# A change to a kernel

A Trainium2 kernel in raw Bass. Each change is traced through the code before it is run; then its result is given, and at the end why.

## The inputs

From the reference program:

~~~python
D_MODEL = 1024
BATCH = 1
SEQ = 256
DEPTH = 1
DEC_BATCH = 8
DEC_SEQ = 4
PAST_LEN = 2048
PAGE_SIZE = 128
D_MIX = D_MODEL
D_ATTN = D_MIX // 2
D_SSM = D_MIX - D_ATTN
HEAD_DIM = 64
N_HEADS = D_ATTN // HEAD_DIM
N_KV_HEADS = 2
GQA_GROUP = N_HEADS // N_KV_HEADS
WINDOW = 128
SSM_GROUP = 16
N_SSM_GROUPS = D_SSM // SSM_GROUP
SSM_STATE = 64
N_EXPERTS = 32
TOP_K = 4
D_FF = D_MODEL
SWIGLU_LIMIT = 7.0
SWIGLU_ALPHA = 1.702
MOE_BLOCK = 128
RMS_EPS = 1e-6
NEG_INF = -1e30
D_KV = N_KV_HEADS * HEAD_DIM
D_IN_PROJ = D_ATTN + 2 * D_KV + D_SSM
kernel_name = 'hymba_swa_sink_s5_moe_step'
~~~

The reference program's inputs, by name, type and shape:

~~~text
x_prompt: float32 [1, 256, 1024]
x_sample: float32 [8, 4, 1024]
cache_k: float32 [1, 8, 128, 2, 64]
cache_v: float32 [1, 8, 128, 2, 64]
state_ssm_re: float32 [1, 8, 32, 64]
state_ssm_im: float32 [1, 8, 32, 64]
norm_mix_g: float32 [1, 1024]
w_in: float32 [1, 1024, 1280]
q_norm_g: float32 [1, 64]
k_norm_g: float32 [1, 64]
attn_sinks: float32 [1, 8]
ssm_lambda_re: float32 [1, 32, 64]
ssm_lambda_im: float32 [1, 32, 64]
ssm_b_re: float32 [1, 32, 64, 16]
ssm_b_im: float32 [1, 32, 64, 16]
ssm_c_re: float32 [1, 32, 16, 64]
ssm_c_im: float32 [1, 32, 16, 64]
ssm_d: float32 [1, 32, 16]
ssm_log_dt: float32 [1, 32]
w_glu: float32 [1, 512, 1024]
b_glu: float32 [1, 1024]
attn_out_norm_g: float32 [1, 512]
ssm_out_norm_g: float32 [1, 512]
w_out: float32 [1, 1024, 1024]
norm_ffn_g: float32 [1, 1024]
w_router: float32 [1, 1024, 32]
b_router: float32 [1, 32]
w_gate_up: float32 [1, 32, 1024, 2048]
b_gate_up: float32 [1, 32, 2048]
w_down: float32 [1, 32, 1024, 1024]
b_down: float32 [1, 32, 1024]
~~~

## The kernel

This version passes the check below. Parts that the changes do not touch are left out, as marked.

~~~python
import numpy as np
import concourse.bass as bass
from concourse import mybir
F32 = mybir.dt.float32
I32 = mybir.dt.int32
U32 = mybir.dt.uint32
ALU = mybir.AluOpType
ACT = mybir.ActivationFunctionType
AX = mybir.AxisListType
P = 128
D = 1024
KT = D // P
# ... lines 13 to 17 left out
CT = DS // P
HD = 64
NG, SG, SS = 32, 16, 64
ST = NG * SS // P
# ... lines 22 to 42 left out
L = 4
# ... lines 44 to 48 left out
ROUND_MAGIC = 1.5 * 2.0 ** 23
LOG_EXP_SET = 6
GELU_C = float(np.sqrt(2 / np.pi))
C_GMIX, C_GFFN, C_GQ, C_GK, C_GATT, C_GSSM, C_BA, C_BG, C_D, C_SINK, C_BR = np.cumsum(
    [0, 8, 8, 1, 1, 4, 4, 4, 4, 4, 10]).tolist()
N_COLS = C_BR + NE
def build(nc, a):
    base = nc.sbuf_base
    base += -base % 32
    marks = {"at": base}
    def sb(name, shape, at, dt=F32):
        t = nc.alloc_sbuf_tensor_at(name, [P] + list(shape), dt, offset=base + at)
        return t
    def sz(*shape):
        return int(np.prod(shape)) * 4
    GU, DN = 0, 65536
    REST = 131072
    gu_ring = [sb(f"gu_ring{k}", [2 * D], GU + k * 8192) for k in range(8)]
    dn_ring = [sb(f"dn_ring{k}", [2, D], DN + k * 8192) for k in range(8)]
    w_in = sb("w_in", [10, KT, P], GU)
    s_p0 = sb("s_p0", [8, P], GU)
    s_p1 = sb("s_p1", [8, 2 * P], GU + 4096)
    pT = sb("pT", [42 * P], GU + 16384)
    sq_a = sb("sq_a", [CT, T], GU)
    s_s = sb("s_s", [2, SAMPLE_KEYS], GU + 40960)
    E = sb("E", [2, ST, PC], GU + 49408)
    yT = sb("yT", [CT, T], GU + 49408)
    uN = sb("uN", [CT, L, NC], GU + 49408)
    kT = sb("kT", [T], GU + 57600)
    vT = sb("vT", [T], GU + 58752)
    v_tok = sb("v_tok", [3, P], GU + 59904)
    q_s = sb("q_s", [CT * NSAMP], GU + 61440)
    p_tab = sb("p_tab", [2, ST, 3], GU + 61952)
    e_tab = sb("e_tab", [2, ST, 9], GU + 62464)
    f_tab = sb("f_tab", [2, ST, 8], GU + 63616)
    V = sb("V", [ST, 2, L + 1, 32], DN)
    W1c = sb("W1c", [L, 2, CT, P], DN + 20480)
    Tz = sb("Tz", [ST, P], DN + 20480)
    G_rot = sb("G_rot", [8, 2, NC], DN + 28672)
    a_h0 = sb("a_h0", [ST, 2, NB], DN + 33280)
    d_sel = sb("d_sel", [CT, 32], DN + 34304)
    c_sel = sb("c_sel", [32], DN + 34816)
    W1 = sb("W1", [4, 2, CT, P], DN + 36864)
    w_glu = sb("w_glu", [CT, D], DN + 36864)
    cacheK = sb("cacheK", [NB, WIN], DN + 53248)
    cacheV = sb("cacheV", [NB, P], DN + 57344)
    bT = sb("bT", [2, CT, P], DN + 61440)
    o = REST
    xT = sb("xT", [KT, T], o); o += 9216
    XG = o
    xg = sb("xg", [KT, T], o)
    r_scan = sb("r_scan", [ST, 2, NC], o); o += 9216
    W16 = o; o += 16384
    Hin = r_scan
    w_out = sb("w_out", [CT, D], W16)
# ... lines 104 to 109 stand in the diff
    xsq = sb("xsq", [KT, T], QQ)
    uT = sb("uT", [CT, T], o)
    U4 = sb("U4", [4, CT, NC], o); o += 4608
    WK = o
    p1 = sb("p1", [2, T], o); p2 = sb("p2", [2, T], o + 2304)
    v_rot = sb("v_rot", [2, T], o + 4608)
    g_rot = [sb(f"g_rot{b}", [2, T], o + 6912 + b * 2304) for b in range(2)]
    b_raw = sb("b_raw", [2, CT, P], WK)
    bb_tmp = sb("bb_tmp", [2, CT, P], WK + 4096)
    c1 = sb("c1", [8, 2, PC], WK)
    c2 = sb("c2", [8, 2, PC], WK + 4096)
    w_rot = sb("w_rot", [8, 2, NC], WK + 8192)
    vv = sb("vv", [5, T], WK + 8192)
    t1 = sb("t1", [2, ST, 4], WK + 13952)
    t2 = sb("t2", [2, ST, 4], WK + 14464)
    o += 14976
    ident = sb("ident", [P], o); o += 512
    ones = sb("ones", [P], o); o += 512
    block_ones = sb("block_ones", [P], o); o += 512
    tri = sb("tri", [P], o); o += 512
    scan_pat = sb("scan_pat", [T], o)
    gT_s = sb("gT_s", [T], o); o += 1152
    iota = sb("iota", [P], o); o += 512
    CTB = o
    cT = sb("cT", [2, ST, 32], o)
    mask_p = sb("mask_p", [2 * P], o)
    mask_s = sb("mask_s", [SAMPLE_KEYS], o + 1024); o += 6144
    cols = sb("cols", [N_COLS], o); o += 352
    h0 = sb("h0", [ST, 2, NB], o); o += 1024
    h_last = sb("h_last", [ST, 2, NB + 1], o); o += 1152
    st_mx = sb("st_mx", [24], o); st_neg = sb("st_neg", [18], o + 96)
    st_sum = sb("st_sum", [18], o + 192); st_snk = sb("st_snk", [18], o + 288); o += 384
    mag = sb("mag", [ST], o); o += 64
    mag4 = sb("mag4", [ST], o); o += 64
    a_st = sb("a_st", [2, ST], o); o += 128
    a_four = sb("a_four", [2, ST], o); o += 128
    flag = sb("flag", [8], o, I32); o += 32
    b_gu = sb("b_gu", [NE * 16], o); o += 2048
    goh_s = sb("goh_s", [3, P], o)
    b_dn = sb("b_dn", [NE * KT], o); o += 1024
    w_r = sb("w_r", [KT, NE], o); o += 1024
    assert base + o <= nc.sbuf_usable_end, (base + o, nc.sbuf_usable_end)
    par = sb("par", [3, NPAR], W16)
    par_t = [sb(f"par_t{k}", [NPAR], W16 + 3 * sz(NPAR) + k * sz(NPAR)) for k in range(11)]
    x2sq = sb("x2sq", [4, T], WK)
    lgT = sb("lgT", [T], WK + 9600)
    sumT = sb("sumT", [T], WK + 10752)
    fold = sb("fold", [NE], WK + 13952)
    o = W16
    x_tok = [sb(f"x_tok{t}", [D], o + 4096 * t) for t in range(3)]; o += 12288
    gath = sb("gath", [HALF], o); o += 2048
    xe = sb("xe", [4, 2, SLOTS], o); o += 2048
    ye = sb("ye", [HALF], o); o += 2048
    th = sb("th", [4, 2, SLOTS], o); o += 2048
    hT = sb("hT", [4, 2, SLOTS], o); o += 2048
# ... lines 165 to 214 left out
    banks = nc.alloc_psum_tensor("banks", [P, 8 * 512], F32)
    pb = [banks[:, 512 * k:512 * k + 512] for k in range(8)]
# ... lines 217 to 219 left out
    def S(name):
        if name not in sems:
            sems[name] = nc.alloc_semaphore(name)
        return sems[name]
    x_in = [S(f"x_in{h}") for h in range(2)]
    for n in ("par_in cols_in b_in ones_in const_in c_in mask_in cache_in wglu_in wout_in "
# ... lines 226 to 228 left out
              "par_dve par_act w1c_ready v_zero_ready v_power bt_turned bt_ready tz_zero k_ready kd_ready tz_ready "
# ... lines 230 to 251 left out
        order[who] += 1
        ins.then_inc(S(who + "_order"), 1)
        eng.wait_ge(S(who + "_order"), order[who])
    def col(k, n=P):
        return cols[0:n, k:k + 1]
    def wide(ap, axis, n):
        shape = list(ap.shape)
        return ap.unsqueeze(axis).to_broadcast(shape[:axis] + [n] + shape[axis:])
    SCORES = [("p0", 0, 0), ("p0", 1, 0), ("p1", 0, 0), ("p1", 0, 1), ("p1", 1, 0), ("p1", 1, 1),
              ("s", 0, 0), ("s", 0, 1), ("n", 0, 0), ("s", 1, 0), ("s", 1, 1), ("n", 1, 0)]
    TURNS = [("p0", 0, 0), ("p0", 1, 0), ("p1", 0, 0), ("p1", 0, 1), ("p1", 1, 0), ("p1", 1, 1),
             ("s", 0, 0), ("s", 0, 1), ("n", 0, 0), ("s", 1, 0), ("s", 1, 1), ("n", 1, 0)]
    PT_AT, at = [], 0
    for kind, _, _ in TURNS:
        PT_AT.append(at)
        at += 1 if kind == "n" else 4
    assert at == 42
    def load_gu(sp, x, k):
        sp.dma_start(gu_ring[k][:], a["w_gu"][bass.ds(x, 1), k].rearrange("o p f -> (o p) f")).then_inc(gu_in[k], 16)
    def load_dn(sp, x, c, j):
        k = 4 * j + c
        sp.dma_start(dn_ring[k][:], a["w_dn"][bass.ds(x, 1), c].rearrange("o p k f -> (o p) k f")).then_inc(dn_in[k], 16)
    def first_gu(sp, slots):
        for k in slots:
            sp.dma_start(gu_ring[k][:], a["w_gu"][0, k]).then_inc(gu_in[k], 16)
    def first_dn(sp, j):
        for c in range(4):
            sp.dma_start(dn_ring[4 * j + c][:], a["w_dn"][j, c]).then_inc(dn_in[4 * j + c], 16)
    def load_others(sp):
        regs = [sp.alloc_register(f"sp_at{k}") for k in range(3)]
        def expert_at(k, p):
            sp.reg_load(regs[k], ord_e[0:1, p:p + 1] if isinstance(p, int) else ord_e[0:1, bass.ds(p, 1)])
            return sp.snap(regs[k], min_val=0, max_val=NE - 1)
        def gu(x, p_before):
            for k in range(8):
                sp.wait_ge(S("gu_used"), p_before * 8 + (k + 1))
                load_gu(sp, x, k)
        sp.wait_ge(S("order_ready"), 1)
        def dn(x, p_before, j):
            for c in range(4):
                sp.wait_ge(S("dn_used"), p_before * 4 + (c + 1))
                load_dn(sp, x, c, j)
        with sp.Fori(0, PAIRS - 2) as i:
            x = [expert_at(k, i * 2 + (k + 1)) for k in range(3)]
            gu(x[0], i * 2)
            dn(x[1], i * 2, 0)
            gu(x[1], i * 2 + 1)
            dn(x[2], i * 2 + 1, 1)
        x = [expert_at(k, NE - 3 + k) for k in range(3)]
        gu(x[0], NE - 4)
        dn(x[1], NE - 4, 0)
        gu(x[1], NE - 3)
        gu(x[2], NE - 2)
        dn(x[2], NE - 3, 1)
    def vsq(c):
# ... lines 307 to 316 stand in the diff
            S("y_ready"), 1)
    def gelu_tmp(c):
        return qT[:, c]
    def gelu_square(act, c):
        if c == 0:
            act.wait_ge(S("y_ready"), 16)
        nc.scalar.activation(gelu_tmp(c), yT[:, c], ACT.Square).then_inc(S("ysq_ready"), 1)
    def gelu_tanh(act, c):
        act.wait_ge(S("y_poly"), c + 1)
        nc.scalar.activation(gelu_tmp(c), gelu_tmp(c), ACT.Tanh, scale=GELU_C).then_inc(S("tanh_ready"), 1)
    block = nc.Block()
    block.__enter__()
    @block.sync
    def _(sp):
        for h in range(2):
            sp.dma_start(xT[:, 4 * h:4 * h + 4, :], a["xT"][:, 4 * h:4 * h + 4, :]).then_inc(x_in[h], 16)
        for c in range(CT):
            sp.dma_start(w_in[:, c], a["w_in"][:, c]).then_inc(wu_in[c], 16)
        for c in range(3):
            sp.dma_start(w_in[:, 4 + 2 * c:6 + 2 * c], a["w_in"][:, 4 + 2 * c:6 + 2 * c]).then_inc(wq_in[c], 16)
        sp.dma_start(cacheK[:], a["cacheK"]).then_inc(S("cache_in"), 16)
        sp.dma_start(cacheV[:], a["cacheV"]).then_inc(S("cache_in"), 16)
        sp.dma_start(w_r[:], a["w_r"]).then_inc(S("late_in"), 16)
        sp.dma_start(b_gu[:], a["b_gu"]).then_inc(S("late_in"), 16)
        sp.dma_start(b_dn[:], a["b_dn"]).then_inc(S("late_in"), 16)
        for d in range(L):
            tau = L - 1 - d
            sp.wait_ge(S("w1c_ready"), d + 1)
            for j in range(4):
                sp.dma_start(W1[32 * tau:32 * tau + 32, j], W1c[32 * j:32 * j + 32, d]).then_inc(S("w1_in"), 16)
        sp.wait_ge(S("v_zero_ready"), 2)
        sp.dma_start(mask_p[:], a["mask_p"]).then_inc(S("mask_in"), 16)
        sp.dma_start(mask_s[:], a["mask_s"]).then_inc(S("mask_in"), 16)
        sp.dma_start(w_out[:], a["w_out"][:, 0:CT]).then_inc(S("wout_in"), 16)
        sp.wait_ge(S("qk_ready"), 2)
        sp.wait_ge(S("v_tok_ready"), 3)
        sp.wait_ge(S("v_ready"), 1)
        sp.dma_start(a["new_k"][:], kT[:, P:T]).then_inc(S("out_done"), 16)
        sp.dma_start(a["new_v"][:], vT[:, P:T]).then_inc(S("out_done"), 16)
# ... lines 356 to 361 stand in the diff
        first_gu(sp, range(0, 6))
        sp.wait_ge(S("y_done"), 4)
        sp.wait_ge(S("hlast_ready"), 2)
        first_dn(sp, 0)
        sp.wait_ge(S("outA_done"), KT)
        sp.dma_start(w_out[:], a["w_out"][:, CT:2 * CT]).then_inc(S("wout_in"), 16)
        sp.wait_ge(S("glu_done"), 8)
        sp.wait_ge(S("out_done"), 64)
        first_gu(sp, range(6, 8))
        first_dn(sp, 1)
        sp.wait_ge(S("sn_ready"), CT)
        sp.dma_start(entries[:], a["entries"]).then_inc(S("late_in"), 16)
        load_others(sp)
        sp.wait_ge(S("list_ready"), 1)
        items = sp.value_load(flag[0:1, 0:1], min_val=0, max_val=ITEMS)
        n = sp.alloc_register("sp_items")
        x_reg = sp.alloc_register("sp_expert")
        sp.reg_load(n, flag[0:1, 0:1])
        with sp.If_cmp(n, 0, "IS_GT"):
            with sp.Fori(0, n) as j:
                sp.reg_load(x_reg, list_e[0:1, bass.ds(j, 1)])
                x = sp.snap(x_reg, min_val=0, max_val=NE - 1)
                for k in range(8):
                    sp.wait_ge(S("gu_used"), j * 8 + (8 * (NE - 1) + k + 1))
                    load_gu(sp, x, k)
                for c in range(4):
                    sp.wait_ge(S("dn_used"), j * 4 + (4 * (NE - 1) + c + 1))
                    load_dn(sp, x, c, 0)
        for k, c in enumerate((0, 2, 1, 3)):
            sp.wait_ge(S("acc_done"), items * 4 + (4 * NE + k + 1))
            sp.dma_start(a["y"][:, c::4], xT[:, c::4]).then_inc(S("out_done"), 16)
        sp.wait_ge(S("out_done"), 16 * 8)
    @block.tensor
    def _(pe):
        def mm(out, lhsT, rhs, start, stop, **kw):
            return nc.tensor.matmul(out, lhsT, rhs, start=start, stop=stop, **kw)
        pe.wait_ge(S("ones_in"), 16)
        for k in range(KT):
            pe.wait_ge(S("xsq_ready"), k + 1)
            last = mm(pb[4][:, 0:T], ones[:], xsq[:, k], k == 0, k == KT - 1)
        last.then_inc(S("sum_ready"), 1)
        pe.wait_ge(S("xg_ready"), KT)
        for c in range(CT):
            pe.wait_ge(wu_in[c], 16)
            for k in range(KT):
                last = mm(pb[c][:, 0:T], w_in[:, c, k], xg[:, k], k == 0, k == KT - 1)
            last.then_inc(S("u_proj"), 1)
        SUM_BANK = (7, 4, 7, 4, 7)
        def head_sums(i):
            pe.wait_ge(S("sq_ready"), i + 1)
            if i == 1:
                pe.wait_ge(S("ms_ready"), 1)
            if i >= 2:
                pe.wait_ge(S("vs_ready"), i - 1)
            mm(pb[SUM_BANK[i]][:, 0:T], block_ones[:], qsq[:], True, True).then_inc(S("qk_sum"), 1)
# ... lines 417 to 450 left out
        def kernels():
# ... lines 452 to 460 left out
            last.then_inc(S("k_ready"), 1)
        def outputs(j):
            for q in range(CT):
                t = 4 * q + j
                out = pb[j][:, q * NC:(q + 1) * NC]
                mm(out, Tz[:, t], U4[:, j, q], True, False)
# ... lines 467 to 506 left out
                elif kind == "p1":
                    src = s_p1[:, 4 * kv + i, part * P:(part + 1) * P]
                elif kind == "s":
                    src = s_s[:, kv, (4 * part + i) * WIN:(4 * part + i + 1) * WIN]
                else:
                    src = s_s[:, kv, NB * WIN:]
                m = src.shape[1]
                last = pe.transpose(bank[0:m, i * P:(i + 1) * P], src, ident[:])
            last.then_inc(S("pt_turned"), 1)
        def values(n):
            bank = pb[5 + n % 2]
            pe.wait_ge(S("pt_ready"), 12)
            if n == 2:
                pe.wait_ge(S("a_part_ready"), 1)
            for kv in range(2):
                out = bank[HD * kv:HD * kv + HD, :]
                d = slice(HD * kv, HD * kv + HD)
                at = [PT_AT[k] * P for k, u in enumerate(TURNS) if u[1] == kv]
                if n == 0:
                    last = mm(out, v_tok[:, 0, d], pT[:, at[0]:at[0] + 512], True, True, tile_position=(0, HD * kv))
                elif n == 1:
                    for b in range(2):
                        last = mm(out, v_tok[:, b, d], pT[:, at[1 + b]:at[1 + b] + 512], b == 0, b == 1,
                                  tile_position=(0, HD * kv))
                else:
                    pe.wait_ge(S("cache_in"), 32)
                    for b in range(NB):
                        f = at[3 + b // 4] + (b % 4) * P
                        mm(out[:, 0:P], cacheV[:, b, d], pT[:, f:f + P], b == 0, False, tile_position=(0, HD * kv))
                    last = mm(out[:, 0:P], v_tok[0:NSAMP, 2, d], pT[0:NSAMP, at[5]:at[5] + P], False, True,
                              tile_position=(0, HD * kv))
            last.then_inc(S("pv_ready"), 1)
        turn_b(0)
        pe.wait_ge(S("v_ready"), 1)
        pe.wait_ge(S("vs_ready"), 5)
        for t, (f, n) in enumerate(TT):
            pe.transpose(pb[7][0:n, t * P:(t + 1) * P], vT[:, f:f + n], ident[:]).then_inc(S("v_turned"), 1)
        turn_b(1)
        for n in range(6):
            score(n)
        kernels()
        inputs(0)
        for n in range(6, 12):
            score(n)
        for n in range(6):
            turn(n)
        inputs(1)
        for n in range(6, 12):
            turn(n)
        for n in range(3):
            values(n)
        def out_a(m):
            if m >= 4:
                pe.wait_ge(S("xmid_ready"), m - 3)
            for k in range(CT):
# ... lines 562 to 568 stand in the diff
        pe.wait_ge(S("hin_ready"), 2)
        outputs(0)
        pe.wait_ge(S("asq_ready"), 4)
        mm(pb[3][:, 0:T], ones[:], sq_a[:, 0], True, True).then_inc(S("asum_ready"), 1)
        outputs(1)
        outputs(2)
        pe.wait_ge(S("av_ready"), 1)
        outputs(3)
        for m in range(1, KT):
            out_a(m)
        pe.wait_ge(S("wglu_in"), 16)
        for n in range(2 * CT):
            m = n // 2 + CT * (n % 2)
            if n >= 4:
                pe.wait_ge(S("ga_ready" if n % 2 == 0 else "th_glu"), n // 2 - 1)
            for k in range(CT):
                if n == 0:
                    pe.wait_ge(S("gelu_ready"), k + 1)
                last = mm(pb[n % 4][:, 0:T], w_glu[:, k, m * P:(m + 1) * P], yT[:, k], k == 0, k == CT - 1)
            last.then_inc(S("glu_done"), 1)
        pe.wait_ge(S("xmid_ready"), KT)
        for c in range(CT - 1):
            pe.wait_ge(S("ssq_ready"), c + 1)
            mm(pb[4][:, 0:T], ones[:], vsq(c), c == 0, False)
        pe.wait_ge(S("late_in"), 48)
        pe.wait_ge(S("xmid_ready"), KT)
        for i in range(2):
            for q in range(4):
                last = mm(pb[6][NE * q:NE * q + NE, i * P:(i + 1) * P],
                          b_dn[:].rearrange("p (e k) -> p k e", k=KT)[:, 2 * q + i], ident[:], True, True,
                          tile_position=(0, NE * q))
        last.then_inc(S("bdn_turned"), 1)
        def router_part(h):
            def square(q):
                pe.wait_ge(S("x2sq_ready"), 4 * h + q + 1)
                return mm(pb[4][NE * q:NE * q + NE, 0:T], ones[:, 0:NE], x2sq[:, q], h == 0, h == 1,
                          tile_position=(0, NE * q))
            def logit(q):
                k, g = 4 * h + q, (q + 1) % 4
                pe.wait_ge(S("xn_ready"), k + 1)
                return mm(pb[7][NE * g:NE * g + NE, 0:T], w_r[:, k], xg[:, k], h == 0, h == 1, tile_position=(0, NE * g))
            if h == 0:
                pe.wait_ge(S("sv_ready"), 1)
            for q in range(3):
                square(q)
            for q in range(3):
                logit(q)
            square(3).then_inc(S("x2sum_ready"), 1)
            last = logit(3)
            if h == 1:
                last.then_inc(S("logits_ready"), 1)
        pe.wait_ge(S("sn_ready"), CT)
        pe.wait_ge(S("wout_in"), 32)
        for m in range(KT):
            if m >= 4:
# ... lines 624 to 877 left out
    def _(act):
        A = nc.scalar.activation
# ... lines 880 to 911 left out
        A(V[:, :, 0, 0], cT[:, 0], ACT.Copy).then_inc(S("v_zero_ready"), 1)
        A(V[:, :, 1, 0], cT[:, 1], ACT.Copy, scale=-1.0).then_inc(S("v_zero_ready"), 1)
        def head_sum(i):
            act.wait_ge(S("qk_sum"), i + 1)
            A(vv[:, i], pb[(7, 4, 7, 4, 7)[i]][:, 0:T], ACT.Copy, scale=1 / HD).then_inc(S("vs_ready"), 1)
        def place_inputs(j):
            act.wait_ge(S("un_ready"), CT)
            rows = slice(32 * j, 32 * j + 32)
            for tau in range(L):
                A(U4[32 * tau:32 * tau + 32, j], uN[rows, :, tau], ACT.Copy).then_inc(S("u_ready"), 1)
        for i in range(5):
            act.wait_ge(S("proj_done"), i + 1)
            bank = pb[5 + i % 2][:, 0:T]
            if i:
                act.wait_ge(S("qk_sum"), i)
            A(qsq[:], bank, ACT.Square).then_inc(S("sq_ready"), 1)
            A(qT[:, i] if i < 4 else kT[:], bank, ACT.Copy, scale=col(C_GQ if i < 4 else C_GK)).then_inc(
                S("proj_free"), 1)
            if i:
                head_sum(i - 1)
        head_sum(4)
        def place_b(x):
            act.wait_ge(S("bt_turned"), x + 1)
            A(bT[:, x].rearrange("p q c -> p (q c)"), pb[4][:], ACT.Copy).then_inc(S("bt_ready"), 1)
        place_b(0)
        rsqrt(vv[:], vv[:], vv[:], [("vv_ready", 1)], "rq_ready")
        place_b(1)
        for j in range(4):
            place_inputs(j)
        act.wait_ge(S("qk_ready"), 1)
        A(q_s[:].rearrange("p (i q) -> p i q", i=CT), qT[:, :, NP:T], ACT.Copy).then_inc(S("qs_ready"), 1)
        act.wait_ge(S("const_in"), 96)
        act.wait_ge(S("mag4_ready"), 1)
        act.wait_ge(S("proj_done"), 6)
        for t in range(ST):
            last = A(r_scan[:, t], wide(scan_pat[:, 0:T:L], 1, 2), ACT.Copy, scale=mag4[:, t:t + 1])
        last.then_inc(S("r_scan_ready"), 1)
        def softmax_part(n):
            if n == 0:
                pieces = [(s_p0[:, i], i) for i in range(8)]
            elif n == 1:
                pieces = [(s_p1[:, i], 8 + i) for i in range(8)]
            else:
                pieces = [(s_s[:, n - 2], 14 + n)]
            act.wait_ge(S("neg_ready"), 1 if n < 2 else 2)
            for k, (ap, i) in enumerate(pieces):
                last = A(ap, ap, ACT.Exp, bias=st_neg[:, i:i + 1], accum_out=st_sum[:, i:i + 1])
            last.then_inc(S("exp_done"), 1)
        def weights(n):
            if n == 0:
                pieces = [(s_p0[:, i], i) for i in range(8)]
            elif n == 1:
                pieces = [(s_p1[:, i], 8 + i) for i in range(8)]
            else:
                pieces = [(s_s[:, n - 2], 14 + n)]
            act.wait_ge(S("sum_inv"), 1 if n < 2 else 2)
            for ap, i in pieces:
                last = A(ap, ap, ACT.Copy, scale=st_sum[:, i:i + 1])
            last.then_inc(S("p_ready"), 1)
        def sink_part(cols_of):
            A(st_snk[:, cols_of], st_snk[:, cols_of], ACT.Exp).then_inc(S("exp_done"), 1)
        def place_weights(n):
            act.wait_ge(S("pt_turned"), n + 1)
            kind = TURNS[n][0]
            rows, width = (NSAMP, P) if kind == "n" else (P, 512)
            A(pT[0:rows, PT_AT[n] * P:PT_AT[n] * P + width], pb[5 + n % 2][0:rows, 0:width], ACT.Copy).then_inc(
                S("pt_ready"), 1)
        softmax_part(0)
# ... lines 980 to 989 stand in the diff
        softmax_part(3)
        sink_part(slice(16, 18))
        for n in range(6):
            place_weights(n)
        weights(2)
# ... lines 995 to 1000 stand in the diff
            rows = pb[5 + n % 2][:, 0:4 * w].rearrange("p (i q) -> p i q", i=4)
            if n < 2:
                A(sq_a[:, :, n * P:n * P + w], rows, ACT.Square).then_inc(S("asq_ready"), 1)
            for i in range(CT):
                last = A(aT[:, i, n * P:n * P + w], rows[:, i], ACT.Copy, scale=col(C_GATT + i))
            last.then_inc(S("a_part_ready"), 1)
            if n == 2:
                A(sq_a[:, :, n * P:n * P + w], rows, ACT.Square).then_inc(S("asq_ready"), 1)
        for j in range(4):
            act.wait_ge(S("y_done"), j + 1)
            for t in range(2):
                y_piece(A, j, t, ACT.Copy)
            if j == 0:
                rsqrt(v_rot[:, 0], v_rot[:, 0], v_rot[:, 0], [("av_ready", 1)], "ar_ready")
        for c in range(CT):
            gelu_square(act, c)
        for c in range(CT):
            gelu_tanh(act, c)
        for c in range(CT):
            act.wait_ge(S("glu_done"), 2 * c + 1)
            if c >= 2:
                act.wait_ge(S("s_ready"), c - 1)
            A(v_glu(0, c), pb[(2 * c) % 4][:, 0:T], ACT.Identity, scale=0.5, bias=col(C_BA + c)).then_inc(S("ga_ready"), 1)
            act.wait_ge(S("glu_done"), 2 * c + 2)
            A(v_glu(1, c), pb[(2 * c + 1) % 4][:, 0:T], ACT.Tanh, scale=0.25, bias=col(C_BG + c)).then_inc(S("th_glu"), 1)
            if c:
                act.wait_ge(S("s_ready"), c)
                A(vsq(c - 1), uT[:, c - 1], ACT.Square).then_inc(S("ssq_ready"), 1)
        load_log_exp()
        act.wait_ge(S("s_ready"), CT)
        A(vsq(CT - 1), uT[:, CT - 1], ACT.Square).then_inc(S("ssq_ready"), 1)
        rsqrt(v_rot[:, 0], v_rot[:, 0], v_rot[:, 0], [("sv_ready", 1)], "sr_ready")
        for k in range(KT):
            act.wait_ge(S("x2_ready"), k + 1)
            if k == 4:
                act.wait_ge(S("x2sum_ready"), 1)
            if k == 0:
                act.wait_ge(S("sn_ready"), CT)
            A(x2sq[:, k % 4], xT[:, k], ACT.Square).then_inc(S("x2sq_ready"), 1)
        act.wait_ge(S("x2sum_ready"), 2)
        A(sumT[:], pb[4][:, 0:T], ACT.Copy).then_inc(S("r2sum_ready"), 1)
        rsqrt(rt[0:MT], rt[0:MT], rt[0:MT], [("x2v_ready", 2)], "rt_ready")
        act.wait_ge(S("bdn_turned"), 1)
        A(bdnT[:], pb[6][:, 0:2 * P], ACT.Copy).then_inc(S("bdnT_ready"), 1)
        XB = (0, 1, 2, 3, 6, 7)
        act.wait_ge(S("outB_done"), KT)
        for u in range(6):
            act.wait_ge(S("xtok_turned"), u + 1)
            if u == 0:
                act.wait_ge(S("rt_ready"), 1)
            A(x_tok[u // 2][0:MT, (u % 2) * HALF:(u % 2 + 1) * HALF], pb[XB[u]][0:MT, :], ACT.Copy,
              scale=rt[0:MT, u // 2:u // 2 + 1]).then_inc(S("xtok_ready"), 1)
            if u == 3:
                act.wait_ge(S("top_ready"), 1)
                A(ex4[0:MT], ex4[0:MT], ACT.Exp).then_inc(S("exp4_done"), 1)
        def act_gathered(g):
            act.wait_ge(S("gathered"), g + 1)
            A(gath[:], pb[5][:], ACT.Copy).then_inc(S("gath_ready"), 1)
        def act_turned(g):
            act.wait_ge(S("xe_turned"), g + 1)
            A(xe[:].rearrange("p c h s -> p (c h s)"), pb[6][:], ACT.Copy).then_inc(S("xe_ready"), 1)
        def act_gates(b):
            act.wait_ge(S("g_turned"), b + 1)
            A(gT[:], pb[7][:, 0:T], ACT.Copy).then_inc(S("gT_ready"), 1)
        def act_gate(e):
            act.wait_ge(S("g_acc"), e + 1)
            A(raw[:, 0], pb[0][:], ACT.Copy).then_inc(S("g_copied"), 1)
# ... lines 1068 to 1070 left out
        def act_result(p):
            act.wait_ge(S("dn_used"), p * 4 + 4)
            A(ye[:], pb[4][:], ACT.Copy, scale=0.5).then_inc(S("ye_ready"), 1)
        def act_gathered_s(g):
            act.wait_ge(S("gather_s"), g * 2 + 1)
            A(gath_s[:], pb[7][:, 0:2 * P], ACT.Copy).then_inc(S("copied_s"), 1)
        def act_turned_s(g):
            act.wait_ge(S("gather_s"), g * 2 + 2)
            A(xe_s[:].rearrange("p c q s -> p (c q s)"), pb[7][:, 2 * P:4 * P], ACT.Copy).then_inc(S("copied_s"), 1)
        def act_gates_s(s):
            act.wait_ge(S("g_turned_s"), s + 1)
            A(gT_s[:], pb[6][:, 0:T], ACT.Copy).then_inc(S("gT_s_ready"), 1)
        def act_raw_s(p):
            act.wait_ge(S("gu_used"), p * 8 + 8)
            A(raw_s[:], pb[5][:], ACT.Copy).then_inc(S("raw_s_ready"), 1)
# ... lines 1086 to 1088 left out
        def act_result_s(p):
            act.wait_ge(S("dn_used"), p * 4 + 4)
            A(ye_s[:], pb[7][:, 0:2 * P], ACT.Copy, scale=0.5).then_inc(S("ye_s_ready"), 1)
# ... lines 1092 to 1153 left out
    def _(dve):
        X = nc.vector
# ... lines 1156 to 1171 left out
        link(X.scalar_tensor_tensor(out=ta, in0=tb, scalar=-TWO_PI_HI, in1=ta, op0=ALU.mult, op1=ALU.add))
        link(X.scalar_tensor_tensor(out=ta, in0=tb, scalar=-TWO_PI_LO, in1=ta, op0=ALU.mult, op1=ALU.add))
# ... lines 1174 to 1186 left out
        X.scalar_tensor_tensor(out=ta, in0=are, scalar=-1.0, in1=l_re, op0=ALU.add, op1=ALU.mult)
        X.scalar_tensor_tensor(out=ang, in0=are, scalar=-1.0, in1=l_im, op0=ALU.add, op1=ALU.mult)
# ... lines 1189 to 1264 left out
            dve.wait_ge(S("const_in"), 96)
            X.tensor_tensor(o1, h0[:], wide(wide(a_four[:, 0], 2, 2), 3, NB), ALU.mult)
            link(X.tensor_tensor(o2, h0[:], wide(wide(a_four[:, 1], 2, 2), 3, NB), ALU.mult))
            X.tensor_tensor(a_h0[:, :, 0], o1[:, :, 0], o2[:, :, 1], ALU.subtract)
            link(X.tensor_tensor(a_h0[:, :, 1], o1[:, :, 1], o2[:, :, 0], ALU.add))
        def angle_table():
            dve.wait_ge(S("u_ready"), 16)
            def grid8(ap):
                return ap.rearrange("p t (a b) -> p t a b", a=8)
            def slow(x):
                return wide(f_tab[:, x], 3, 8)
            def fast(x):
                return wide(e_tab[:, x, :, 0:8], 2, 8)
            o1 = grid8(c1[:].rearrange("p t x c -> p (t x) c"))
            o2 = grid8(c2[:].rearrange("p t x c -> p (t x) c"))
            X.tensor_tensor(grid8(E[:, 0]), slow(0), fast(0), ALU.mult)
            X.tensor_tensor(o1, slow(1), fast(1), ALU.mult)
            X.tensor_tensor(grid8(E[:, 1]), slow(1), fast(0), ALU.mult)
            link(X.tensor_tensor(o2, slow(0), fast(1), ALU.mult))
            X.tensor_tensor(grid8(E[:, 0]), grid8(E[:, 0]), o1, ALU.subtract)
            link(X.tensor_tensor(grid8(E[:, 1]), grid8(E[:, 1]), o2, ALU.add))
        def recur(half):
            tiles = slice(8 * half, 8 * half + 8)
            x = four.rearrange("p (t f) -> p t f", t=8)[:, :, 0:2 * NC].rearrange("p t (x c) -> p t x c", x=2)
            cos, sin = wide(E[:, 0, tiles], 2, 2), wide(E[:, 1, tiles], 2, 2)
            dve.wait_ge(S("x_ready"), half + 1)
            if half:
                dve.wait_ge(S("hlast_ready"), 1)
            X.tensor_tensor(c1[:], x[:, :, :, 0:PC], cos, ALU.mult)
            X.tensor_tensor(c2[:], x[:, :, :, 0:PC], sin, ALU.mult)
            X.tensor_tensor(w_rot[:, :, :, PC:NC], x[:, :, :, PC:NC], a_h0[:, tiles], ALU.add).then_inc(S("x_free"), 1)
            dve.wait_ge(S("x_free"), half + 1)
            X.tensor_tensor(w_rot[:, :, 0, 0:PC], c1[:, :, 0], c2[:, :, 1], ALU.add)
            link(X.tensor_tensor(w_rot[:, :, 1, 0:PC], c1[:, :, 1], c2[:, :, 0], ALU.subtract))
            if half == 0:
                dve.wait_ge(S("r_scan_ready"), 1)
            link(X.tensor_tensor_scan(G_rot[:].rearrange("p t x c -> p (t x c)"),
                                      r_scan[:, tiles].rearrange("p t x c -> p (t x c)"),
                                      w_rot[:].rearrange("p t x c -> p (t x c)"), 0.0, ALU.mult, ALU.add))
            if half == 0:
                weight_sums(6, slice(16, 18))
            g = G_rot[:, :, :, 0:PC]
            X.tensor_tensor(c1[:], g, cos, ALU.mult)
            link(X.tensor_tensor(c2[:], g, sin, ALU.mult))
            m, e = PC - 1, slice(PC - 1, PC)
            X.tensor_copy(Hin[:, tiles, :, PC:NC], h0[:, tiles])
            X.tensor_tensor(Hin[:, tiles, 0, 1:PC], c1[:, :, 0, 0:m], c2[:, :, 1, 0:m], ALU.subtract)
            X.tensor_tensor(Hin[:, tiles, 1, 1:PC], c1[:, :, 1, 0:m], c2[:, :, 0, 0:m], ALU.add).then_inc(S("hin_ready"), 1)
            X.tensor_tensor(h_last[:, tiles, 0, 0:1], c1[:, :, 0, e], c2[:, :, 1, e], ALU.subtract)
            X.tensor_tensor(h_last[:, tiles, 1, 0:1], c1[:, :, 1, e], c2[:, :, 0, e], ALU.add)
            X.tensor_copy(h_last[:, tiles, :, 1:NB + 1], G_rot[:, :, :, PC:NC]).then_inc(S("hlast_ready"), 1)
        def skip_selector():
            dve.wait_ge(S("w1_in"), 16 * 4 * L)
            link(X.tensor_reduce(c_sel[:], ident[:].rearrange("p (j c) -> p c j", j=4), AX.X, ALU.add))
            link(X.tensor_tensor(d_sel[:], wide(cols[:, C_D:C_D + CT], 2, 32), wide(c_sel[:], 1, CT), ALU.mult))
# ... lines 1320 to 1332 stand in the diff
            X.reciprocal(st_sum[:, part], st_sum[:, part]).then_inc(S("sum_inv"), 1)
        def masked_scores(n):
            kind, kv, part = SCORES[n]
            bank = pb[5 + n % 2]
            dve.wait_ge(S("score_ready"), n + 1)
            if n == 0:
                dve.wait_ge(S("mask_in"), 32)
            sc = HD ** -0.5
            if kind == "p0":
                ops = [(s_p0[:, 4 * kv + i], bank[:, i * P:(i + 1) * P], mask_p[:, P:2 * P], 4 * kv + i) for i in range(4)]
            elif kind == "p1":
                ops = [(s_p1[:, 4 * kv + 2 * part + i], bank[:, i * 2 * P:(i + 1) * 2 * P], mask_p[:],
                        8 + 4 * kv + 2 * part + i) for i in range(2)]
            elif kind == "s":
                f = part * 512
                ops = [(s_s[:, kv, f:f + 512], bank[:], mask_s[:, f:f + 512], 16 + 3 * kv + part)]
            else:
                ops = [(s_s[:, kv, NB * WIN:], bank[:, 0:NSAMP], mask_s[:, NB * WIN:], 18 + 3 * kv)]
            for out, ps, mask, k in ops:
                last = X.tensor_tensor_reduce(out, ps, mask, sc, -3e38, ALU.add, ALU.max, st_mx[:, k:k + 1])
            last.then_inc(S("score_used"), 1)
        def maxima_prompt():
            sink8 = cols[:, C_SINK:C_SINK + 8]
            dve.wait_ge(S("score_used"), 6)
            X.tensor_tensor(st_neg[:, 0:8], st_mx[:, 0:8], sink8, ALU.max)
            link(X.tensor_tensor(st_neg[:, 8:16], st_mx[:, 8:16], sink8, ALU.max))
            X.tensor_tensor(st_snk[:, 0:8], sink8, st_neg[:, 0:8], ALU.subtract)
            link(X.tensor_tensor(st_snk[:, 8:16], sink8, st_neg[:, 8:16], ALU.subtract))
            X.tensor_scalar(st_neg[:, 0:16], st_neg[:, 0:16], -1.0, None, ALU.mult).then_inc(S("neg_ready"), 1)
        def maxima_sample():
            sink2 = cols[:, C_SINK + 8:C_SINK + 10]
            dve.wait_ge(S("score_used"), 12)
            link(X.tensor_reduce(st_mx[:, 22:24], st_mx[:, 16:22].rearrange("p (k j) -> p k j", k=2), AX.X, ALU.max))
            link(X.tensor_tensor(st_neg[:, 16:18], st_mx[:, 22:24], sink2, ALU.max))
            link(X.tensor_tensor(st_snk[:, 16:18], sink2, st_neg[:, 16:18], ALU.subtract))
            X.tensor_scalar(st_neg[:, 16:18], st_neg[:, 16:18], -1.0, None, ALU.mult).then_inc(S("neg_ready"), 1)
        def norm_finish(bank, dst, n, eps, ready, signal):
            dve.wait_ge(S(ready), 1)
            X.tensor_scalar(dst, pb[bank][:, 0:T], 1 / n, eps, ALU.mult, ALU.add).then_inc(S(signal), 1)
        def gelu_poly(c):
            dve.wait_ge(S("ysq_ready"), c + 1)
            link(X.tensor_scalar(gelu_tmp(c), gelu_tmp(c), 0.044715, 1.0, ALU.mult, ALU.add))
            X.tensor_tensor(gelu_tmp(c), gelu_tmp(c), yT[:, c], ALU.mult).then_inc(S("y_poly"), 1)
        def gelu_end(c):
            dve.wait_ge(S("tanh_ready"), c + 1)
            X.scalar_tensor_tensor(out=yT[:, c], in0=gelu_tmp(c), scalar=1.0, in1=yT[:, c], op0=ALU.add,
                                   op1=ALU.mult).then_inc(S("gelu_ready"), 1)
        def xmid(m):
            dve.wait_ge(S("outA_done"), m + 1)
            if m:
                dve.wait_ge(S("xmid_ready"), m)
            link(X.tensor_tensor(v_rot[:, 1], pb[4 + m % 4][:, 0:T], v_rot[:, 0], ALU.mult))
            X.tensor_tensor(xT[:, m], xT[:, m], v_rot[:, 1], ALU.add).then_inc(S("xmid_ready"), 1)
        dve.wait_ge(S("proj_done"), 6)
        X.tensor_tensor(vT[:], pb[6][:, 0:T], r_mix[:], ALU.mult).then_inc(S("v_ready"), 1)
        dve.wait_ge(S("rq_ready"), 1)
        X.tensor_tensor(qT[:], qT[:], vv[:, 0:CT], ALU.mult).then_inc(S("qk_ready"), 1)
        X.tensor_tensor(kT[:], kT[:], vv[:, CT], ALU.mult).then_inc(S("qk_ready"), 1)
        powers(p_tab, 0, 1, 1)
        powers(p_tab, 1, 1, 1)
        start_tables()
        dve.wait_ge(S("v_turned"), 3)
        for t, (f, n) in enumerate(TT):
            X.tensor_copy(v_tok[0:n, t], pb[7][0:n, t * P:(t + 1) * P]).then_inc(S("v_tok_ready"), 1)
        for n in range(6):
            masked_scores(n)
            if n == 0:
                powers(e_tab, 1, 1, 1)
            if n == 1:
                powers(e_tab, 1, 2, 2)
            if n == 2:
                powers(e_tab, 1, 4, 4)
        maxima_prompt()
        middle_tables()
        powers(f_tab, 1, 1, 1)
        powers(f_tab, 1, 2, 2)
        powers(f_tab, 1, 4, 3)
        sample_start()
        skip_selector()
        skip_term()
        angle_table()
        for n in range(6, 12):
            masked_scores(n)
# ... lines 1416 to 1422 stand in the diff
        dve.wait_ge(S("asq_ready"), 3)
        X.tensor_tensor(sq_a[:, 0], sq_a[:, 0], sq_a[:, 1], ALU.add)
        link(X.tensor_tensor(sq_a[:, 2], sq_a[:, 2], sq_a[:, 3], ALU.add))
        X.tensor_tensor(sq_a[:, 0], sq_a[:, 0], sq_a[:, 2], ALU.add).then_inc(S("asq_ready"), 1)
        for j in range(4):
            dve.wait_ge(S("y_done"), j + 1)
            for t in range(2, 4):
                y_piece(X.tensor_copy, j, t)
            if j == 0:
                norm_finish(3, v_rot[:, 0], DS, EPS, "asum_ready", "av_ready")
        dve.wait_ge(S("ar_ready"), 1)
        xmid(0)
        for c in range(CT):
            gelu_poly(c)
        for c in range(CT):
            gelu_end(c)
        for m in range(1, KT):
            xmid(m)
        for c in range(CT):
            dve.wait_ge(S("ga_ready"), c + 1)
            dve.wait_ge(S("th_glu"), c + 1)
            X.scalar_tensor_tensor(out=uT[:, c], in0=v_glu(1, c), scalar=1.0, in1=v_glu(0, c), op0=ALU.add,
                                   op1=ALU.mult).then_inc(S("s_ready"), 1)
            dve.wait_ge(S("s_ready"), c + 1)
            X.tensor_scalar(aT[:, c], uT[:, c], col(C_GSSM + c), None, ALU.mult).then_inc(S("sn_ready"), 1)
        norm_finish(4, v_rot[:, 0], DS, 4 * EPS, "ssum_ready", "sv_ready")
        X.tensor_reduce(fold[:], ident[:].rearrange("p (j c) -> p c j", j=4), AX.X, ALU.add)
        X.memset(pos[:], -1.0)
        X.memset(list_f[:], 0.0)
        X.memset(list_shift[:], 0.0)
        X.memset(one_row[:], 1.0)
        X.tensor_copy(iota2[:, 0], iota[:, 0:SLOTS])
        r = 2
        X.tensor_copy(rank_at[:, 0:2], iota[:, 0:2])
        for kind in ("many", "mid", "few"):
            at = [p for p in range(2, NE) if KINDS[p] == kind]
            while at:
                step = at[1] - at[0] if len(at) > 1 else 1
                n = next((m for m in range(1, len(at)) if at[m] != at[0] + m * step), len(at))
                X.tensor_copy(rank_at[:, at[0]:at[n - 1] + 1:step], iota[:, r:r + n])
                at, r = at[n:], r + n
        link(X.tensor_copy(iota2[:, 1], iota[:, 0:SLOTS]))
        dve.wait_ge(S("sr_ready"), 1)
        dve.wait_ge(S("xmid_ready"), KT)
        for m in range(KT):
            dve.wait_ge(S("outB_done"), m + 1)
            link(X.tensor_tensor(v_rot[:, 1], pb[m % 4][:, 0:T], v_rot[:, 0], ALU.mult))
            X.tensor_tensor(xT[:, m], xT[:, m], v_rot[:, 1], ALU.add).then_inc(S("x2_ready"), 1)
            dve.wait_ge(S("x2_ready"), m + 1)
            X.tensor_scalar(xg[:, m], xT[:, m], col(C_GFFN + m), None, ALU.mult).then_inc(S("xn_ready"), 1)
        M = slice(0, MT)
        dve.wait_ge(S("logits_ready"), 1)
        X.tensor_copy(lgT[:], pb[7][:, 0:T]).then_inc(S("x2v_ready"), 1)
        dve.wait_ge(S("logits_ready"), 2)
        X.tensor_scalar(rt[M], pb[4][M, 0:3], 1 / D, EPS, ALU.mult, ALU.add).then_inc(S("x2v_ready"), 1)
# ... lines 1478 to 1504 left out
        link(X.scalar_tensor_tensor(out=Q, in0=pb[4][M, 0:3 * NE].rearrange("p (t e) -> p t e", t=3), scalar=1.0,
                                    in1=sel[M], op0=ALU.add, op1=ALU.mult))
# ... lines 1507 to 1583 left out
        link(X.scalar_tensor_tensor(out=key[:], in0=cnt[:], scalar=float(SLOTS), in1=ids, op0=ALU.mult, op1=ALU.subtract))
# ... lines 1585 to 1694 left out
    def _(pool):
# ... lines 1696 to 1698 left out
        G.memset(Tz[:], 0.0).then_inc(S("tz_zero"), 1)
# ... lines 1700 to 1803 left out
~~~

## The check

Each version is built for the chip and then run in the instruction-level simulator with its race detector on. The run must end, and the outputs must be finite and agree with the reference within bounds. A version can fail by a data race, a semaphore race, a deadlock, NaN or inf, wrong values, a read of memory that it has not written, or a refusal by the build. The simulator fills memory that was never written with NaN and refuses most reads of bytes that still belong to an earlier tile.

## Change 1, to the kernel above

~~~diff
--- before.py
+++ after.py
@@ -104,6 +104,7 @@
     QQ = o
     qT = sb("qT", [CT, T], o); o += 4608
     aT = sb("aT", [CT, T], o)
+    taps = sb("taps", [CT, P], o)
     ms = sb("ms", [T], o)
     r_mix = sb("r_mix", [T], o + 1152)
     qsq = sb("qsq", [T], o + 2304); o += 4608
@@ -307,10 +308,10 @@
         return (p1, p2)[c // 2][:, c % 2]
     def v_glu(x, c):
         return g_rot[c % 2][:, x]
-    def toeplitz_block(copy, j, tau, *how):
+    def toeplitz_block(sp, j, tau):
         n = P - 32 * tau
-        copy(Tz[32 * tau:32 * tau + 32].rearrange("p (q j) c -> p q j c", j=4)[:, :, j, 32 * tau:],
-             pb[7][32 * j:32 * j + 32].rearrange("p (q c) -> p q c", q=CT)[:, :, 0:n], *how).then_inc(S("tz_ready"), 1)
+        sp.dma_start(Tz[32 * tau:32 * tau + 32].rearrange("p (q j) c -> p q j c", j=4)[:, :, j, 32 * tau:],
+                     taps[32 * j:32 * j + 32, :, 0:n]).then_inc(S("tz_ready"), 16)
     def y_piece(copy, j, t, *how):
         rows = slice(32 * t, 32 * t + 32)
         copy(yT[32 * j:32 * j + 32, :, t:T:L], pb[j][rows, 0:CT * NC].rearrange("p (q c) -> p q c", q=CT), *how).then_inc(
@@ -356,6 +357,11 @@
         sp.wait_ge(S("cache_in"), 32)
         sp.dma_start(a["roll_k"][:], cacheK[:, :, NS:WIN]).then_inc(S("out_done"), 16)
         sp.dma_start(a["roll_v"][:], cacheV[NS:WIN]).then_inc(S("out_done"), 16)
+        sp.wait_ge(S("kd_ready"), 2)
+        sp.wait_ge(S("tz_zero"), 1)
+        for j in range(4):
+            for tau in range(4):
+                toeplitz_block(sp, j, tau)
         sp.wait_ge(S("x_ready"), 2)
         sp.dma_start(w_glu[:], a["w_glu"]).then_inc(S("wglu_in"), 16)
         sp.wait_ge(S("asum_ready"), 1)
@@ -562,7 +568,7 @@
                 last = mm(pb[4 + m % 4][:, 0:T], w_out[:, k, m * P:(m + 1) * P], aT[:, k], k == 0, k == CT - 1)
             last.then_inc(S("outA_done"), 1)
         pe.wait_ge(S("wout_in"), 16)
-        pe.wait_ge(S("tz_ready"), 16)
+        pe.wait_ge(S("tz_ready"), 16 * 16)
         pe.wait_ge(S("a_part_ready"), 3)
         out_a(0)
         pe.wait_ge(S("x_free"), 2)
@@ -980,10 +986,7 @@
         softmax_part(1)
         sink_part(slice(0, 16))
         act.wait_ge(S("kd_ready"), 1)
-        act.wait_ge(S("tz_zero"), 1)
-        for j in range(2):
-            for tau in range(4):
-                toeplitz_block(A, j, tau, ACT.Copy)
+        A(taps[:, :, 32:P], pb[7].rearrange("p (q c) -> p q c", q=CT)[:, :, 32:P], ACT.Copy).then_inc(S("kd_ready"), 1)
         weights(0)
         weights(1)
         softmax_part(2)
@@ -995,6 +998,7 @@
         weights(3)
         for n in range(6, 12):
             place_weights(n)
+        act.wait_ge(S("tz_ready"), 16 * 16)
         for n in range(3):
             act.wait_ge(S("pv_ready"), n + 1)
             w = P if n < 2 else NSAMP
@@ -1320,13 +1324,7 @@
         def skip_term():
             dve.wait_ge(S("k_ready"), 1)
             now = pb[7].rearrange("p (q c) -> p q c", q=CT)[:, :, 0:32]
-            X.tensor_tensor(now, now, d_sel[:], ALU.add).then_inc(S("kd_ready"), 1)
-        def toeplitz():
-            dve.wait_ge(S("kd_ready"), 1)
-            dve.wait_ge(S("tz_zero"), 1)
-            for j in range(2, 4):
-                for tau in range(4):
-                    toeplitz_block(X.tensor_copy, j, tau)
+            X.tensor_tensor(taps[:, :, 0:32], now, d_sel[:], ALU.add).then_inc(S("kd_ready"), 1)
         def weight_sums(done, part):
             dve.wait_ge(S("exp_done"), done)
             link(X.tensor_tensor(st_sum[:, part], st_sum[:, part], st_snk[:, part], ALU.add))
@@ -1416,7 +1414,6 @@
             if n == 8:
                 weight_sums(3, slice(0, 16))
         maxima_sample()
-        toeplitz()
         recur(0)
         recur(1)
         dve.wait_ge(S("hlast_ready"), 2)
~~~

### Trace

**Step 1. Hunks in order.**
- `taps = sb("taps", [CT, P], o)` adds a name at aT's offset and advances nothing.
- `toeplitz_block` becomes an SP DMA from taps to Tz, with tz_ready +16.
- SP gains waits on kd_ready 2 and tz_zero 1, then 16 DMAs, before its x_ready wait.
- PE's tz_ready threshold goes from 16 to 256.
- ACT loses its tz_zero wait and eight block copies. It gains one copy of pb[7] columns 32:P into taps, with kd_ready +1.
- ACT gains a tz_ready 256 wait before its aT writes.
- DVE's `skip_term` writes taps columns 0:32 instead of pb[7]. `toeplitz` and its call go.

**Step 2. Bytes of taps.** T is 1152/4 = 288 and CT is 4, since aT's slot is 4608 = 4·288·4. taps takes 4·128·4 = 2048 bytes, relative 0 to 2048. That lies over ms (0–1152) and most of r_mix (1152–2304), and stops short of qsq at 2304. It also lies inside aT. `o` is unchanged, so no space is added.

Are ms and r_mix dead when taps is written? The last printed r_mix read is `X.tensor_tensor(vT[:], pb[6][:, 0:T], r_mix[:], ALU.mult)` on DVE. On that same engine `skip_term` comes much later, behind six `masked_scores` and many linked operations with completion waits. `v_ready` is also consumed by PE before the v turns, and those feed `v_tured` back to DVE; the printed name is `dve.wait_ge(S("v_turned"), 3)`. So that read has finished.

ms has no printed read after the normalisation. The lines that produce ms_ready, vv_ready and un_ready are left out, so a late reader on Pool cannot be excluded from print. ACT's part of taps comes after its own `act.wait_ge(S("un_ready"), CT)`.

**Step 3. Who fills taps.** `X.tensor_tensor(taps[:, :, 0:32], now, d_sel[:], ALU.add)` covers columns 0–31 of every q. ACT's copy covers 32–127 of every q. Both span 128 partitions, so all 512 columns are written before any read. Operand shapes are [128,4,32] on each side for DVE and [128,4,96] for ACT. DVE has one PSUM input and one SBUF input, and the Trainium skill's PSUM page allows at most one tensor input from PSUM. The output is SBUF fp32. d_sel was finished by `link` in `skip_selector`.

**Step 4. pb[7] traffic.** Can ACT's read meet DVE's read or PE's write of the bank? DVE waits `k_ready` 1, reads, then increments kd_ready to 1. ACT reads after `act.wait_ge(S("kd_ready"), 1)`, so it is behind both. DVE's `toeplitz` copies no longer read pb[7], which removes those later reads.

PE's next printed write of pb[7] is `out_a(3)`, as 4 + 3 % 4 = 7. That is behind `pe.wait_ge(S("tz_ready"), 16 * 16)`, which implies kd_ready 2 and hence ACT's finished read. The scores, turns and values use banks 5 and 6. The body of `inputs` is left out.

**Step 5. kd_ready.** The values are 0, 1 by DVE, 2 by ACT. ACT's increment follows its own wait on 1, so only DVE can satisfy that wait. SP's `sp.wait_ge(S("kd_ready"), 2)` needs both. No ambiguity remains, and both halves of taps have landed when SP goes on.

**Step 6. The sixteen DMAs.**
- j=0, tau=0: n=128. Destination is Tz rows 0–31, t=0,4,8,12, columns 0–127. Source is taps rows 0–31, all q, columns 0–127. Both are [32,4,128].
- j=1, tau=2: n=64. Destination is rows 64–95, t=1,5,9,13, columns 64–127. Source is rows 32–63, columns 0–63.
- j=3, tau=3: n=32. Destination is rows 96–127, t=3,7,11,15, columns 96–127. Source is rows 96–127, columns 0–31.

The old copy took `pb[7]` column q·128 + c for c in 0:n, so the same values arrive. The old pb[7] columns 0:32 had been overwritten with the sum; taps 0:32 now holds that sum. Destinations differ in t or in partition rows, so they never overlap. Dim 0 alone steps partitions on both sides, and the last dim is contiguous, as the DMA page asks. Source and destination are both fp32, so HWDGE needs no cast.

**Step 7. Tz beneath the DMAs.** Tz shares bytes with W1c (DN+20480). The zeroing increments tz_zero, and SP waits on it directly before the first block, so zeros precede data. W1c's printed readers are the w1_in DMAs. Pool's three lines before the memset are left out, but that order is not altered by this diff.

**Step 8. tz_ready count.** 16 DMAs × 16 = 256. The Trainium skill's DMA page warns that partial counts across DMAs sharing a semaphore prove nothing. Here both PE and ACT wait for the full sum 256, which is reachable only when every DMA has landed. Engine increments of 1 no longer go to this semaphore.

**Step 9. aT over taps.** The first aT write is in `for n in range(3)`: `A(aT[:, i, n * P:n * P + w], ...)`. Just before the loop stands `act.wait_ge(S("tz_ready"), 16 * 16)`, so all source reads are done. DVE's and ACT's taps writes precede the DMAs as well. Without that line the DMA reads would race; with it they do not.

**Step 10. Is there a cycle?** ACT waits 256 after `place_weights(11)`. SP reaches the blocks after w1c_ready, v_zero_ready, qk_ready, v_tok_ready, v_ready and cache_in, all of which arise before the scores end. kd_ready 1 needs `skip_term`, which needs `kernels()`, placed after `score(5)` on PE. kd_ready 2 needs ACT past `softmax_part(1)`, placed before `weights(0)`.

Does SP's new stop delay something needed for that? Next on SP are w_glu and then the ring loads, used by PE only after `out_a`. In the passing code ACT took tz_zero before `weights(0)`, while SP's x_ready 2 needs `inputs(1)`, after `turn(5)`. So tz_zero cannot depend on SP work beyond that point. The chain runs forward.

**Step 11. Waits removed.** DVE lost waits on kd_ready (its own) and tz_zero. After them comes `recur(0)`, writing c1, c2, w_rot and G_rot. G_rot starts at DN+28672, exactly where Tz ends (20480 + 8192). It lies over W1c's tail, which DVE covers with `dve.wait_ge(S("w1_in"), 16 * 4 * L)`. No printed DVE write relies on tz_zero. ACT lost tz_zero but writes Tz no more. PE reads Tz after 256, and `first_dn` overwrites it only after `y_done` 4.

**Step 12. Forecast.** No failing access was found. The riskiest new access is the reuse of aT's bytes while SDMA still reads taps, closed by ACT's tz_ready 256 wait. The remaining doubt is an unprinted late reader of ms or r_mix. The version is expected to pass.

Verdict before the run: it passes the check (chance of passing: 84 in 100).

### Result

The version passed the check. It also gave the right result on a Trainium2 chip.

## Why change 1 passed

A near version failed with a data race:

~~~text
PsumBankConflict: PSUM bank conflict (core 0): DVE READ(banks) and the earlier Activation READ(banks) both use PSUM bank 7, partitions 0-31, and nothing orders them: the earlier instruction is Activation instruction #100 and engine DVE is only synchronized with Activation instructions through #49.
Prior Instruction I-3375 : ACT Activation wait:S[k_ready]>=1 out=[dt.float32@taps_99_set+32:[[512, 128], [128, 4], [1, 96]]] in=[dt.float32@banks_set+3616:[[4096, 128], [128, 4], [1, 96]], 0, 1, 0] func=ActivationFunctionType.Copy  update:S[kd_ready]++1
[cut]
~~~

From that version to this one:

~~~diff
--- before.py
+++ after.py
@@ -986,5 +986,5 @@
         softmax_part(1)
         sink_part(slice(0, 16))
-        act.wait_ge(S("k_ready"), 1)
+        act.wait_ge(S("kd_ready"), 1)
         A(taps[:, :, 32:P], pb[7].rearrange("p (q c) -> p q c", q=CT)[:, :, 32:P], ACT.Copy).then_inc(S("kd_ready"), 1)
         weights(0)
@@ -999,4 +999,5 @@
         for n in range(6, 12):
             place_weights(n)
+        act.wait_ge(S("tz_ready"), 16 * 16)
         for n in range(3):
             act.wait_ge(S("pv_ready"), n + 1)
~~~

The easiest place to break is bank 7, which two engines now read for the same block. `skip_term` on DVE waits `k_ready`, reads columns 0–31 of each q, and increments `kd_ready` to 1. ACT copies columns 32–127 of the same bank into `taps` on all 128 partitions, behind `act.wait_ge(S("kd_ready"), 1)`. DVE's read has therefore completed before ACT's begins.

The near version had `act.wait_ge(S("k_ready"), 1)` there. Both reads then hung only on PE's increment. The message shows ACT's I-3375 waiting `S[k_ready]>=1` and reading bank 7, against a DVE read that nothing orders. The printed part of the message does not name the DVE instruction; it is likely `skip_term`'s `tensor_tensor`. The columns are disjoint, which does not help. The deciding rule is on the PSUM page: two engines may not use one bank and 32-partition quadrant at once, reads against reads included. Message and page agree; no chip run of the near version is shown.

In the kernel before the change ACT also waited `kd_ready`, and the two engines' parallel block copies lay in different quadrants: j 0–1 on ACT (partitions 0–63), j 2–3 on DVE (64–127).

The reuse of aT's bytes holds because ACT waits `tz_ready` at 256, all 16 DMAs times 16, before writing `aT`. The near version lacked this wait too, but the printed message reports only the bank conflict.

The trace in hindsight. Step 4 decided it: it asked whether ACT's read could meet DVE's in pb[7] and closed that with the `kd_ready` wait, one of the two lines the near version lacked. Steps 8 and 9 close the aT overlay: 16 × 16 = 256.

Step 2 left open an unprinted late reader of `ms` or `r_mix`; the passing run settles that for the simulator's race detector, and the correct chip result shows no visible harm. Step 4 noted the unprinted body of `inputs`, step 7 Pool's unprinted lines before the `Tz` memset, and step 10 relied on unprinted producers such as that of `w1c_ready`.

To carry over. When a copy out of PSUM moves to another engine or widens to all partitions, check every other engine's access to that bank in the same quadrants, reads and disjoint columns included. A shared wait on the producer does not order two readers; where two engines read one bank and quadrant, one must be ordered after the other, as by a wait.
